# A change to a kernel

A Trainium2 kernel in Tile. Each change is traced through the code before it is run; then its result is given, and at the end why.

## The inputs

From the reference program:

~~~python
D_MODEL = 1024
BATCH = 1
SEQ = 256
DEPTH = 2
N_EVEN = (DEPTH + 1) // 2
N_ODD = DEPTH // 2
A_QK_DIM = 64
A_V_DIM = 2 * A_QK_DIM
A_WIDTH = D_MODEL // 2
A_HEADS = A_WIDTH // A_V_DIM
ROPE_DIM = A_QK_DIM // 4
ROPE_THETA = 500000.0
Q_BLOCK = 128
B_WIDTH = D_MODEL // 2
B_HEADS = 8
B_HEAD_DIM = B_WIDTH // B_HEADS
CONV_WIDTH = 4
LRU_C = 8.0
IN_WIDTH = 3 * A_WIDTH + 2 * B_WIDTH
POOL_WINDOWS = (2, 4, 8, 16)
POOL_GROUPS = len(POOL_WINDOWS)
POOL_GROUP_DIM = D_MODEL // POOL_GROUPS
FFN_DIM = 2816
N_EXPERTS = 8
TOP_K = 2
EXPERT_DIM = 3584
NORM_EPS = 1e-6
SUBLN_EPS = 1e-5
kernel_name = "hybrid_diffattn_rglru_pool_moe"
~~~

The reference program's inputs, by name, type and shape:

~~~text
x: float32 [1, 256, 1024]
ln_mix_even: float32 [1, 1024]
w_in_even: float32 [1, 1024, 2560]
lam_q1: float32 [1, 64]
lam_k1: float32 [1, 64]
lam_q2: float32 [1, 64]
lam_k2: float32 [1, 64]
subln_g: float32 [1, 128]
conv_w: float32 [1, 4, 512]
conv_b: float32 [1, 512]
rg_wa: float32 [1, 8, 64, 64]
rg_ba: float32 [1, 8, 64]
rg_wx: float32 [1, 8, 64, 64]
rg_bx: float32 [1, 8, 64]
rg_lam: float32 [1, 512]
w_out_even: float32 [1, 1024, 1024]
ln_ffn_even: float32 [1, 1024]
ffn_wg: float32 [1, 1024, 2816]
ffn_wu: float32 [1, 1024, 2816]
ffn_wd: float32 [1, 2816, 1024]
ln_mix_odd: float32 [1, 1024]
pool_w: float32 [1, 4, 256, 256]
pool_scale: float32 [1, 1024]
ln_ffn_odd: float32 [1, 1024]
router_w: float32 [1, 1024, 8]
moe_wg: float32 [1, 8, 1024, 3584]
moe_wu: float32 [1, 8, 1024, 3584]
moe_wd: float32 [1, 8, 3584, 1024]
final_g: float32 [1024]
~~~

## The kernel

This version passes the check below. Parts that the changes do not touch are left out, as marked.

~~~python
import math
from contextlib import ExitStack
import numpy as np
import concourse.bass as bass
import concourse.tile as tile
from concourse import mybir
from concourse._compat import with_exitstack
F32 = mybir.dt.float32
F32R = mybir.dt.float32r
BF16 = mybir.dt.bfloat16
I32 = mybir.dt.int32
U32 = mybir.dt.uint32
AF = mybir.ActivationFunctionType
OP = mybir.AluOpType
AX = mybir.AxisListType
P = 128
S = 256
D = 1024
KD = D // P
NT = S // P
W = 2048
H = 4
FFN = 2816
FC = FFN // 256
E = 8
ED = 3584
EC = ED // 256
WINDOWS = (2, 4, 8, 16)
NEG = -1.0e30
RA, RB = 5, 3
MOE0 = 10 + 4 + 3 * FC + 1
LAM_INIT = 0.8 - 0.6 * math.exp(-0.3 * 0)
C_ID, C_MASK, C_TRI, C_ONE, C_IOTA, C_ROPE, C_BAND = 0, 128, 256, 384, 512, 640, 704
NB = 3 * 4 * P
C_END = C_BAND + NB
Q_LNE, Q_LNF, Q_LNO, Q_LNR, Q_SUB, Q_CW, Q_CB, Q_BA, Q_BX, Q_LAM = 0, 8, 16, 24, 32, 33, 49, 53, 57, 61
Q_END = 65
R_OG, R_FG, R_PS, R_LQ = 0, D, 2 * D, 3 * D
R_END = 3 * D + 256
@with_exitstack
def hybrid_kernel(ctx, tc, x, cst, prm, row, gate, rtr, w_in, w_out, w_gu, w_dn, w_pool, m_gu, m_dn, out, dbg=None):
    nc = tc.nc
    act, dve, pool, pe, sp = nc.scalar, nc.vector, nc.gpsimd, nc.tensor, nc.sync
    ctx.enter_context(tc.manual_schedule())
    keep = ctx.enter_context(tc.tile_pool(name="keep", bufs=1))
    raws = ctx.enter_context(tc.tile_pool(name="raws", bufs=RA))
    halves = ctx.enter_context(tc.tile_pool(name="halves", bufs=3))
    ps = ctx.enter_context(tc.tile_pool(name="ps", bufs=1, space=bass.MemoryType.PSUM))
    def bank(tag, name):
        return ps.tile([P, 512], F32, tag=tag, name=name, bufs={"acc": 4, "gu": 3, "tp": 1}[tag])
    def dump(name, ap):
        if dbg is not None and name in dbg:
            nc.sync.dma_start(dbg[name], ap)
    h = keep.tile([P, NT, D], F32, name="h")
    cs = keep.tile([P, C_BAND], F32, name="cs")
    pr = keep.tile([P, Q_END], F32, name="pr")
    act.dma_start(cs[:, 0:P], cst[:, 0:P])
    act.dma_start(pr, prm)
    for t in range(NT):
        sp.dma_start(h[:, t, :], x[t * P:(t + 1) * P, :])
    ident = cs[:, C_ID:C_ID + P]
    order = [("in", w_in[i]) for i in range(10)]
    order += [("out", w_out[i]) for i in range(4)]
    for c in range(FC + 1):
        if c < FC:
            order += [("gu", w_gu[2 * c]), ("gu", w_gu[2 * c + 1])]
        if c > 0:
            order += [("dn", w_dn[c - 1])]
# ... lines 69 to 75 left out
    slots = [raws] * RA
    def load_to(n):
        while at["load"] < min(n, len(order)):
            i = at["load"]
            r = slots[at["slot"] % len(slots)].tile([P, W], F32, tag="raw", name=f"raw{i}")
            at["slot"] += 1
            cut = 2 if i < 2 else 1
            for a in range(cut):
                s_ = slice(a * W // cut, (a + 1) * W // cut)
                sp.dma_start(r[:, s_], order[i][1][:, s_])
            raw[i] = r
            at["load"] += 1
    def split_half(i, a, cut):
        if i >= len(order):
            return
        r = raw[i]
        if a == 0:
            if order[i][0] == "pool":
                v_ = r.rearrange("p (g k c) -> p g k c", g=4, k=2)
                scale = rows_["ps"].rearrange("p (g c) -> p g c", g=4)
                for k in range(2):
                    pool.tensor_tensor(v_[:, :, k, :], v_[:, :, k, :], scale, op=OP.mult)
            split[i] = [halves.tile([P, W], F32R, tag=tag, name=f"{tag}{i}") for tag in ("hi", "lo")]
        hi, lo = split[i]
        s_ = slice(a * W // cut, (a + 1) * W // cut)
        act.activation(hi[:, s_], r[:, s_], AF.Copy)
        dve.tensor_sub(lo[:, s_], r[:, s_], hi[:, s_].bitcast(F32))
        if a == cut - 1:
            del raw[i]
    def run_piece(products, jobs=None, cut=2):
        i = at["piece"]
        at["piece"] += 1
        mms = products(*split.pop(i))
        n = len(mms)
        for q in range(4):
            if q == 0:
                load_to(i + 1 + len(slots))
            if q % (4 // cut) == 0:
                split_half(i + 2, q * cut // 4, cut)
            for job in (jobs or {}).get(q, ()):
                job()
            for dst, l, r, start, stop in mms[q * n // 4:(q + 1) * n // 4]:
                pe.matmul(dst, l, r, start=start, stop=stop)
    def three(lh, ll, rh, rl):
        return ((lh, rh), (ll, rh), (lh, rl))
    def halve(dh, dl, src, scale=None):
        if scale is None:
            act.activation(dh, src, AF.Copy)
            dve.tensor_sub(dl, src, dh.bitcast(F32))
        else:
            act.activation(dh, src, AF.Copy, scale=scale)
            dve.scalar_tensor_tensor(dl, src, scale, dh.bitcast(F32), op0=OP.mult, op1=OP.subtract)
    nwt = keep.tile([P, 2, 8], F32, name="nwt")
    def rstd_of(dst, src, n, eps):
        w = src.shape[-1]
        v_, t_ = nwt[:, 0, 0:w], nwt[:, 1, 0:w]
        dve.tensor_scalar(v_, src, 1.0 / n, eps, op0=OP.mult, op1=OP.add)
        dve.tensor_scalar(dst.bitcast(I32), v_.bitcast(I32), -0.5, float(0x5F3759DF), op0=OP.mult, op1=OP.add)
        for _ in range(3):
            dve.scalar_tensor_tensor(t_, dst, -0.5, dst, op0=OP.mult, op1=OP.mult)
            dve.tensor_mul(t_, t_, v_)
            dve.scalar_tensor_tensor(dst, t_, 1.5, dst, op0=OP.add, op1=OP.mult)
    ssq = keep.tile([P, NT, 4], F32, name="ssq")
    ss2 = keep.tile([P, NT], F32, name="ss2")
    rs = keep.tile([P, NT], F32, name="rs")
    junk = keep.tile([P, D // 2], BF16, name="junk")
    idb = keep.tile([P, P], BF16, name="idb")
    def squares(j, n):
        w = D // n
        for t in range(NT):
            act.activation(junk[:, 0:w], h[:, t, j * w:(j + 1) * w], AF.Square, accum_out=ssq[:, t, j:j + 1])
    def finish_rs(n):
        dve.tensor_reduce(ss2, ssq[:, :, 0:n], axis=AX.X, op=OP.add)
        rstd_of(rs, ss2, D, 1e-6)
    def new_xt(name):
        return [keep.tile([P, KD, S], F32R, tag="x" + p, name=name + p, bufs=2) for p in "hl"]
    def transpose_pair(kk):
        b = bank("gu", f"xt{kk}").rearrange("p (k s) -> p k s", k=2)
        for k2 in range(2):
            for t in range(NT):
                k = 2 * kk + k2
                pe.transpose(b[:, k2, t * P:(t + 1) * P], h[:, t, k * P:(k + 1) * P], ident)
        return b
    def halve_pair(kk, b, dst, gain):
        for k2 in range(2):
            k = 2 * kk + k2
            halve(dst[0][:, k, :], dst[1][:, k, :], b[:, k2, :], gain[:, k:k + 1])
    load_to(RA)
    rows_ = {}
    with tc.tile_pool(name="mix", bufs=1) as mx:
        act.dma_start(cs[:, P:C_BAND], cst[:, P:C_BAND])
        lq = mx.tile([P, 256], F32, name="lq")
        act.dma_start(lq, row[:, R_LQ:R_END].to_broadcast([P, 256]))
        gw = mx.tile([P, 4, 2, P], F32, name="gw")
        act.dma_start(gw, gate)
        xt = new_xt("xm")
        xth, xtl = xt
        for kk in range(4):
            b = transpose_pair(kk)
            halve_pair(kk, b, xt, pr[:, Q_LNE:Q_LNE + 8])
            if kk < 2:
                split_half(0, kk, 2)
        for a in range(2):
            split_half(1, a, 2)
        dg = mx.tile([P, NT, P], F32, name="dg")
        rsr = mx.tile([P, S], F32, name="rsr")
        rs2 = rsr.rearrange("p (o s) -> p o s", o=1).to_broadcast([P, 2, S])
        def rs_row_a():
            for t in range(NT):
                dve.tensor_scalar(dg[:, t, :], ident, rs[:, t:t + 1], None, op0=OP.mult)
        def rs_row_b():
            b = bank("tp", "rsr")
            for t in range(NT):
                pe.matmul(b[:, t * P:(t + 1) * P], cs[:, C_ONE:C_ONE + P], dg[:, t, :], start=True, stop=True)
            act.activation(rsr, b[:, 0:S], AF.Copy)
        maskb = mx.tile([P, NT, 512], BF16, name="maskb")
        xb = mx.tile([P, 4, S + 4], F32, name="xb")
        st = mx.tile([P, 8, 4], F32, name="st")
        lam = pr[:, Q_LAM:Q_LAM + 4]
        z, y, y2, pp, nsp, psp = (st[:, i, :] for i in range(6))
        lv = mx.tile([P, 8], F32, name="lv")
        nlam = lv[:, 5:6]
        gs8 = mx.tile([P, 1], F32, name="gs8")
        def prepare_a():
            pool.memset(xb[:, :, 0:4], 0.0)
            pool.tensor_scalar(y, lam, -1.0, 0.0, op0=OP.mult, op1=OP.max)
            pool.tensor_scalar(z, lam, 0.0, None, op0=OP.max)
            pool.tensor_tensor(z, z, y, op=OP.add)
            act.activation(z, z, AF.Exp, scale=-1.0)
            pool.tensor_tensor(lq[:, 0:128], lq[:, 0:128], lq[:, 128:256], op=OP.mult)
            dve.tensor_reduce(lv[:, 0:2], lq[:, 0:128].rearrange("p (a d) -> p a d", a=2), axis=AX.X, op=OP.add)
            act.activation(lv[:, 2:4], lv[:, 0:2], AF.Exp)
            pool.tensor_scalar(y2, z, 2.0, None, op0=OP.add)
            dve.reciprocal(y2, y2)
        def prepare_b():
            pool.tensor_tensor(z, z, y2, op=OP.mult)
            pool.tensor_tensor(y2, z, z, op=OP.mult)
# ... lines 213 to 226 left out
            for i in range(4):
                pool.tensor_copy(maskb[:, 0, i * P:(i + 1) * P], cs[:, C_MASK:C_MASK + P])
                if i % 2:
                    pool.tensor_copy(maskb[:, 1, i * P:(i + 1) * P], cs[:, C_MASK:C_MASK + P])
        def channels(b):
            def products(hi, lo):
                hi, lo = (w.rearrange("p (k c) -> p k c", k=KD) for w in (hi, lo))
                return [(b[:, c, :], w[:, k, c * P:(c + 1) * P], x_[:, k, :], k == 0 and i == 0, k == KD - 1 and i == 2)
                        for c in range(2) for i, (w, x_) in enumerate(three(hi, lo, xth, xtl)) for k in range(KD)]
            return products
        def tokens(bs, a):
            def products(hi, lo):
                hi, lo = (w.rearrange("p (k c) -> p k c", k=4) for w in (hi, lo))
                return [(bs[t], x_[:, 4 * a + k, t * P:(t + 1) * P], w[:, k, :], 4 * a + k == 0 and i == 0,
                         4 * a + k == KD - 1 and i == 2)
                        for k in range(4) for i, (x_, w) in enumerate(three(xth, xtl, hi, lo)) for t in range(NT)]
            return products
        def ch_bank(nm):
            return bank("acc", nm).rearrange("p (c s) -> p c s", c=2)
        cv = mx.tile([P, 4, S], F32, name="cv")
        qk = mx.tile([P, NT, 2, 512], F32, name="qk")
        v = mx.tile([P, NT, 512], F32, name="v")
        qkT = [mx.tile([P, H, S], F32, name=f"{n}T") for n in "qk"]
        def xb_out(b, pc):
            dve.tensor_tensor(xb[:, 2 * pc:2 * pc + 2, 4:], b, rs2, op=OP.mult)
        def conv(ch):
            act.activation(cv[:, ch, :], xb[:, ch, 4:], AF.Identity, bias=pr[:, Q_CB + ch:Q_CB + ch + 1],
                           scale=pr[:, Q_CW + 12 + ch:Q_CW + 13 + ch])
            for j in range(3):
                i = Q_CW + j * 4 + ch
                dve.scalar_tensor_tensor(cv[:, ch, :], xb[:, ch, 1 + j:1 + j + S], pr[:, i:i + 1], cv[:, ch, :],
                                         op0=OP.mult, op1=OP.add)
        ri = mx.tile([P, 2, 4, S], F32, name="ri")
        gbank = {}
        def gates_a(g, cc):
            b = gbank[g, cc] = bank("gu", f"g{g}{cc}").rearrange("p (c s) -> p c s", c=2)
            for c in range(2):
                pe.matmul(b[:, c, :], gw[:, 2 * cc + c, g, :], cv[:, 2 * cc + c, :], start=True, stop=True)
        def gates_b(g, cc):
            b = gbank[g, cc]
            for c in range(2):
                ch = 2 * cc + c
                bi = (Q_BA, Q_BX)[g] + ch
                act.activation(ri[:, g, ch, :], b[:, c, :], AF.Sigmoid, bias=pr[:, bi:bi + 1])
        la = mx.tile([P, 4, S], F32, name="la")
        th = mx.tile([P, 4, S], F32, name="th")
        a2, rec = ri[:, 0], th
        fl = "p c s -> p (c s)"
        def lru_a():
            for ch in range(4):
                act.activation(la[:, ch, :], ri[:, 0, ch, :], AF.Exp, scale=nsp[:, ch:ch + 1])
                act.activation(th[:, ch, :], ri[:, 0, ch, :], AF.Tanh, scale=psp[:, ch:ch + 1])
            pool.tensor_tensor(cv, cv, ri[:, 1], op=OP.mult)
        def lru_b():
            act.activation(a2, la, AF.Square)
            dve.scalar_tensor_tensor(th.rearrange(fl), a2.rearrange(fl), 1.0, th.rearrange(fl), op0=OP.add, op1=OP.mult)
        def lru_c():
            act.activation(th, th, AF.Sqrt)
            dve.tensor_mul(cv, cv, th)
        def lru_d():
            for ch in range(4):
                dve.tensor_tensor_scan(rec[:, ch, :], la[:, ch, :], cv[:, ch, :], 0.0, op0=OP.mult, op1=OP.add)
        def qk_out(bs, a, t):
            act.activation(qk[:, t, a, :], bs[t], AF.Copy, scale=rs[:, t:t + 1])
        def v_out(bs, t):
            act.activation(v[:, t, :], bs[t], AF.Copy, scale=rs[:, t:t + 1])
        def rope(t, a):
            e_ = (pool, dve)[a]
            r0 = C_ROPE + t * 32
            r_ = mx.tile([P, 2, 8, 16], F32, name="rt", bufs=2)
            q8 = qk[:, t, a, :].rearrange("p (g d) -> p g d", d=64)[:, :, 0:16]
            co = cs[:, r0:r0 + 16].rearrange("p (o c) -> p o c", o=1).to_broadcast([P, 8, 16])
            e_.tensor_tensor(r_[:, 0], q8, co, op=OP.mult)
            for half in range(2):
                sn = cs[:, r0 + 16 + 8 * half:r0 + 24 + 8 * half].rearrange("p (o c) -> p o c", o=1).to_broadcast([P, 8, 8])
                e_.tensor_tensor(r_[:, 1, :, 8 * half:8 * half + 8], q8[:, :, 8 - 8 * half:16 - 8 * half], sn, op=OP.mult)
            e_.tensor_tensor(q8, r_[:, 0], r_[:, 1], op=OP.add)
        qb = {}
        def qkT_a(a, hp):
            b = qb[a, hp] = bank("gu", f"qkT{a}{hp}").rearrange("p (h s) -> p h s", h=2)
            for h2 in range(2):
                for t in range(NT):
                    hd = 2 * hp + h2
                    pe.transpose(b[:, h2, t * P:(t + 1) * P], qk[:, t, a, hd * P:(hd + 1) * P], ident)
        def qkT_b(a, hp):
            (act.copy if hp else dve.tensor_copy)(qkT[a][:, 2 * hp:2 * hp + 2, :], qb[a, hp])
        ws, sb, es = {}, {}, {}
        sm = mx.tile([P, NT, 6, 8], F32, name="sm")
        mxs, nmx, sums, rcp, rat = (sm[:, :, i, :] for i in range(5))
        GROUPS = {0: (0, 0, 4), 1: (1, 0, 2), 2: (1, 2, 2)}
        def scores_a(g):
            t, h0, hs = GROUPS[g]
            nk = (t + 1) * P
            bb = sb[g] = [bank("acc", f"sc{t}{h0}{m}") for m in range(2)]
            for m in range(2):
                pe.matmul(bb[m], idb, maskb[:, t, :], start=True, stop=False)
            for i in range(hs):
                for m in range(2):
                    pe.matmul(bb[m][:, i * nk:(i + 1) * nk], qkT[0][m * 64:(m + 1) * 64, h0 + i, t * P:(t + 1) * P],
                              qkT[1][m * 64:(m + 1) * 64, h0 + i, 0:nk], start=False, stop=i == hs - 1)
        def scores_b(g):
            t, h0, hs = GROUPS[g]
            for m in range(2):
                gs = slice(4 * m + h0, 4 * m + h0 + hs)
                dve.tensor_reduce(mxs[:, t, gs], sb[g][m].rearrange("p (h s) -> p h s", h=hs), axis=AX.X, op=OP.max)
            for m in range(2):
                gs = slice(4 * m + h0, 4 * m + h0 + hs)
                pool.tensor_scalar(nmx[:, t, gs], mxs[:, t, gs], -0.125, None, op0=OP.mult)
        def scores_c(g):
            t, h0, hs = GROUPS[g]
            nk = (t + 1) * P
            for i in range(hs):
                e = es[t, h0 + i] = mx.tile([P, 2, S], F32, name="ex", bufs=4)
                for m in range(2):
                    c = 4 * m + h0 + i
                    act.activation(e[:, m, 0:nk], sb[g][m][:, i * nk:(i + 1) * nk], AF.Exp, bias=nmx[:, t, c:c + 1],
                                   scale=0.125, accum_out=sums[:, t, c:c + 1])
        def scores_d(g):
            t, h0, hs = GROUPS[g]
            nk = (t + 1) * P
            h_a, h_b = slice(h0, h0 + hs), slice(4 + h0, 4 + h0 + hs)
            dve.reciprocal(rcp[:, t, h_b], sums[:, t, h_b])
            dve.reciprocal(rcp[:, t, h_a], sums[:, t, h_a])
            dve.scalar_tensor_tensor(rat[:, t, h_a], sums[:, t, h_a], nlam, rcp[:, t, h_b], op0=OP.mult, op1=OP.mult)
            for hd in range(h0, h0 + hs):
                e = es[t, hd]
                dve.scalar_tensor_tensor(e[:, 0, 0:nk], e[:, 1, 0:nk], rat[:, t, hd:hd + 1], e[:, 0, 0:nk],
                                         op0=OP.mult, op1=OP.add)
        wb = {}
        def weights_a(g):
            t, h0, hs = GROUPS[g]
            b = wb[g] = bank("gu", f"wT{g}")
            n = t + 1
            for i in range(hs):
                for kt in range(n):
                    pe.transpose(b[:, (i * n + kt) * P:(i * n + kt + 1) * P], es[t, h0 + i][:, 0, kt * P:(kt + 1) * P], ident)
        def weights_b(g, eng):
            w_ = ws[g] = mx.tile([P, 512], F32, name=f"wT{g}")
            eng(w_, wb[g])
        ob = {}
        nrm = mx.tile([P, 3, 8], F32, name="nrm")
        def values_a(t):
            o = ob[t] = bank("gu", f"o{t}")
            for hd in range(H):
                g, i = (0, hd) if t == 0 else (1 + hd // 2, hd % 2)
                for kt in range(t + 1):
                    j = i * (t + 1) + kt
                    pe.matmul(o[:, hd * P:(hd + 1) * P], ws[g][:, j * P:(j + 1) * P], v[:, kt, hd * P:(hd + 1) * P],
                              start=kt == 0, stop=kt == t)
        def values_b(t):
            for hd in range(H):
                act.activation(junk[:, 0:P], ob[t][:, hd * P:(hd + 1) * P], AF.Square,
                               accum_out=nrm[:, 0, 4 * t + hd:4 * t + hd + 1])
        def values_c():
            n3 = [nrm[:, i, :].rearrange("p (t h) -> p t h", t=NT) for i in range(3)]
            r0 = rcp[:, :, 0:4]
            dve.tensor_mul(n3[0], n3[0], r0)
            dve.tensor_mul(n3[0], n3[0], r0)
            rstd_of(nrm[:, 1, :], nrm[:, 0, :], P, 1e-5)
            dve.tensor_mul(n3[1], n3[1], r0)
        def values_d(t):
            m = nrm[:, 1, 4 * t:4 * t + 4].rearrange("p (h o) -> p h o", o=1).to_broadcast([P, H, P])
            dve.tensor_tensor(qk[:, t, 0, :].rearrange("p (h d) -> p h d", h=H), ob[t].rearrange("p (h d) -> p h d", h=H),
                              m, op=OP.mult)
        mt = new_xt("mt")
        mth, mtl = mt
        def outT_a(hp):
            b = qb[2, hp] = bank("gu", f"oT{hp}").rearrange("p (h s) -> p h s", h=2)
            for h2 in range(2):
                for t in range(NT):
                    hd = 2 * hp + h2
                    pe.transpose(b[:, h2, t * P:(t + 1) * P], qk[:, t, 0, hd * P:(hd + 1) * P], ident)
        def outT_b(hp):
            halve(mth[:, 2 * hp:2 * hp + 2, :], mtl[:, 2 * hp:2 * hp + 2, :], qb[2, hp], gs8)
        gb = xb[:, :, 4:]
        def gb_a(b, c):
            dve.tensor_tensor(gb[:, c, :], b, rsr, op=OP.mult)
            act.activation(gb[:, c, :], gb[:, c, :], AF.Gelu_apprx_tanh)
        def gb_b(c):
            dve.tensor_mul(rec[:, c, :], rec[:, c, :], gb[:, c, :])
            halve(mth[:, 4 + c, :], mtl[:, 4 + c, :], rec[:, c, :])
        F = lambda f, *a: (lambda: f(*a))
        x0, x1 = ch_bank("x0"), ch_bank("x1")
        run_piece(channels(x0), {1: [F(squares, 0, 2), F(squares, 1, 2)], 2: [F(finish_rs, 2), rs_row_a], 3: [rs_row_b]})
        run_piece(channels(x1), {0: [F(xb_out, x0, 0), prepare_a], 1: [F(conv, 0)], 2: [F(conv, 1), prepare_b]})
        bq = [bank("acc", f"q{t}") for t in range(NT)]
        run_piece(tokens(bq, 0), {0: [F(xb_out, x1, 1)], 1: [F(conv, 2)], 2: [F(conv, 3)], 3: [F(gates_a, 0, 0)]})
        run_piece(tokens(bq, 1), {0: [F(gates_a, 0, 1), F(gates_b, 0, 0)], 1: [F(gates_b, 0, 1), F(gates_a, 1, 0)],
                                  2: [F(gates_a, 1, 1), F(gates_b, 1, 0)], 3: [F(gates_b, 1, 1)]})
        dump("cv", cv)
        bk = [bank("acc", f"k{t}") for t in range(NT)]
        run_piece(tokens(bk, 0), {0: [F(qk_out, bq, 0, 0), F(rope, 0, 0), F(qk_out, bq, 0, 1), F(rope, 1, 0)], 1: [lru_a],
                                  3: [lru_b]})
        run_piece(tokens(bk, 1), {0: [F(qkT_a, 0, 0), lru_c], 1: [F(qkT_a, 0, 1), F(qkT_b, 0, 0)], 2: [F(qkT_b, 0, 1), lru_d]})
        dump("rec", rec)
        bv = [bank("acc", f"v{t}") for t in range(NT)]
        run_piece(tokens(bv, 0), {0: [F(qk_out, bk, 1, 0), F(rope, 0, 1), F(qk_out, bk, 1, 1), F(rope, 1, 1)],
                                  2: [F(qkT_a, 1, 0), F(qkT_a, 1, 1)], 3: [F(qkT_b, 1, 0), F(qkT_b, 1, 1)]})
        run_piece(tokens(bv, 1), {0: [F(scores_a, 0)], 1: [F(scores_b, 0)],
                                  2: [F(scores_c, 0)], 3: [F(scores_a, 1), F(scores_d, 0), F(scores_b, 1)]})
        g0 = ch_bank("g0")
        run_piece(channels(g0), {0: [F(weights_a, 0), F(scores_c, 1), F(v_out, bv, 0),
                                     F(v_out, bv, 1)],
                                 1: [F(weights_b, 0, dve.tensor_copy), F(scores_a, 2), F(scores_d, 1)],
                                 2: [F(scores_b, 2), F(weights_a, 1), F(scores_c, 2), F(values_a, 0)],
                                 3: [F(weights_b, 1, act.copy), F(values_b, 0), F(scores_d, 2), F(weights_a, 2)]})
        g1 = ch_bank("g1")
        run_piece(channels(g1), {0: [F(weights_b, 2, act.copy), F(gb_a, g0[:, 0, :], 0), F(gb_a, g0[:, 1, :], 1), F(values_a, 1)],
                                 1: [F(values_b, 1), F(gb_b, 0), values_c],
                                 2: [F(gb_b, 1), F(values_d, 0), F(values_d, 1)],
                                 3: [F(outT_a, 0), F(outT_a, 1), F(outT_b, 0), F(outT_b, 1), F(gb_a, g1[:, 0, :], 2), F(gb_b, 2)]})
        gb_a(g1[:, 1, :], 3)
        gb_b(3)
        dump("at0", qk[:, 0, 0, :])
    late = ctx.enter_context(tc.tile_pool(name="late", bufs=1))
    rawb = ctx.enter_context(tc.tile_pool(name="rawb", bufs=RB))
    mid_ctx = ExitStack()
    work = mid_ctx.enter_context(tc.tile_pool(name="work", bufs=2))
    xt = new_xt("xf")
    xth, xtl = xt
    def out_products(b):
        def products(hi, lo):
            hi, lo = (w.rearrange("p (k c) -> p k c", k=KD) for w in (hi, lo))
            return [(b[:, t, :], m[:, k, t * P:(t + 1) * P], w[:, k, :], k == 0 and i == 0, k == KD - 1 and i == 2)
                    for t in range(NT) for k in range(KD) for i, (m, w) in enumerate(three(mth, mtl, hi, lo))]
        return products
    def mixed(pc, b):
        hv = h[:, :, pc * 256:(pc + 1) * 256]
        dve.tensor_add(hv, hv, b)
        squares(pc, 4)
    def mixed_t(pc):
        halve_pair(pc, transpose_pair(pc), xt, pr[:, Q_LNF:Q_LNF + 8])
    prev = None
    for pc in range(4):
        b = bank("acc", f"wo{pc}").rearrange("p (t c) -> p t c", t=NT)
        run_piece(out_products(b), {0: [F(mixed, *prev)], 1: [F(mixed_t, prev[0])]} if prev else None)
        prev = (pc, b)
    mixed(*prev)
    def row_of(r0):
        r = late.tile([P, D], F32, tag="row", name=f"row{r0}")
        sp.dma_start(r, row[:, r0:r0 + D].to_broadcast([P, D]))
        return r
    hh = late.tile([P, NT, D], F32R, name="hh")
    hl = late.tile([P, NT, D], F32R, name="hl")
    mid = mid_ctx.enter_context(tc.tile_pool(name="mid", bufs=1))
    rw = mid.tile([P, KD, E], F32, name="rw")
    bah = mid.tile([P, 3, 4, P], F32R, name="bah")
    bal = mid.tile([P, 4, P], F32R, name="bal")
    def load_late():
        sp.dma_start(rw, rtr)
        rows_["ps"] = row_of(R_PS)
        for i in range(2):
            t_ = late.tile([P, (i + 1) * 512], F32, tag="hg", name=f"bnd{i}", bufs=2)
            sp.dma_start(t_, cst[:, C_BAND + 512 * i:C_BAND + 512 * (1 + 2 * i)])
            rows_[i] = t_
    def bands():
        for i in range(2):
            pool.tensor_copy(bah[:, i:1 + 2 * i], rows_[i].rearrange("p (b g s) -> p b g s", g=4, s=P))
        pool.tensor_tensor(bal, rows_[0].rearrange("p (g s) -> p g s", g=4), bah[:, 0].bitcast(F32), op=OP.subtract)
        for k in range(KD):
            pool.tensor_scalar(rw[:, k, :], rw[:, k, :], pr[:, Q_LNR + k:Q_LNR + k + 1], None, op0=OP.mult)
    acc, het = {}, {}
    def gate_up(bs, a):
        def products(hi, lo):
            hi, lo = (w.rearrange("p (k c) -> p k c", k=4) for w in (hi, lo))
            return [(bs[t], x_[:, 4 * a + k, t * P:(t + 1) * P], w[:, k, :], 4 * a + k == 0 and i == 0,
                     4 * a + k == KD - 1 and i == 2)
                    for k in range(4) for t in range(NT) for i, (x_, w) in enumerate(three(xth, xtl, hi, lo))]
        return products
    def down(c):
        def products(hi, lo):
            hi, lo = (w.rearrange("p (k c) -> p k c", k=2) for w in (hi, lo))
            th_, tl_ = het.pop(c)
            if c == 0:
                for n in range(2):
                    for t in range(NT):
                        acc[t, n] = bank("acc", f"dn{t}{n}")
            return [(acc[t, n], x_[:, k, t * P:(t + 1) * P], w[:, k, n * 512:(n + 1) * 512], c == 0 and k == 0 and i == 0,
                     c == FC - 1 and k == 1 and i == 2)
                    for n in range(2) for t in range(NT) for k in range(2) for i, (x_, w) in enumerate(three(th_, tl_, hi, lo))]
        return products
    def hidden_a(c, bs):
        he = het[c] = [work.tile([P, 256], F32, name="he", bufs=3) for t in range(NT)]
        for t in range(NT):
            sg = work.tile([P, 256], F32, name="sg", bufs=2)
            act.activation(sg, bs[t][:, 0:256], AF.Silu, scale=rs[:, t:t + 1])
            dve.scalar_tensor_tensor(he[t], sg, rs[:, t:t + 1], bs[t][:, 256:512], op0=OP.mult, op1=OP.mult)
    def hidden_b(c):
        b = bank("tp", f"heT{c}").rearrange("p (k s) -> p k s", k=2)
        for k2 in range(2):
            for t in range(NT):
                pe.transpose(b[:, k2, t * P:(t + 1) * P], het[c][t][:, k2 * P:(k2 + 1) * P], ident)
        het[c] = b
    def hidden_c(c):
        th_ = work.tile([P, 2, S], F32R, name="heth", bufs=2)
        tl_ = work.tile([P, 2, S], F32R, name="hetl", bufs=2)
        halve(th_, tl_, het[c])
        het[c] = (th_, tl_)
    for c in range(FC):
        bs = [bank("gu", f"gu{c}{t}") for t in range(NT)] if c else None
        jobs = {}
        if c == 0:
            mixed_t(3)
            finish_rs(4)
            dump("h1", h[:, 0, :])
            bs = [bank("gu", f"gu{c}{t}") for t in range(NT)]
            slots += [rawb] * RB
            jobs = {3: [load_late]}
        if c == 2:
            jobs = {1: [bands]}
        run_piece(gate_up(bs, 0), jobs)
        run_piece(gate_up(bs, 1))
        if c > 0:
            run_piece(down(c - 1), {0: [F(hidden_a, c, bs)], 2: [F(hidden_b, c)], 3: [F(hidden_c, c)]})
        else:
            hidden_a(c, bs)
            jobs0 = c
        if c == 0:
            first = (c, bs)
            hidden_b(c)
            hidden_c(c)
    run_piece(down(FC - 1))
    xp = new_xt("xp")
    gain = pr[:, Q_LNO:Q_LNO + 8]
    for n in range(2):
        for t in range(NT):
            hv = h[:, t, n * 512:(n + 1) * 512]
            dve.tensor_add(hv, hv, acc[t, n])
        for kk in (2 * n, 2 * n + 1):
            halve_pair(kk, transpose_pair(kk), xp, gain)
        squares(n, 2)
    finish_rs(2)
    dump("h2", h[:, 0, :])
    pz = {}
    def pool_products(hi, lo):
        hi, lo = (w.rearrange("p (g k c) -> p g k c", g=4, k=2) for w in (hi, lo))
        out = []
        for n in range(2):
            for t in range(NT):
                b = pz[t, n] = bank("acc", f"pw{t}{n}").rearrange("p (g c) -> p g c", g=2)
                out += [(b[:, g2, :], x_[:, 4 * n + 2 * g2 + k2, t * P:(t + 1) * P], w[:, 2 * n + g2, k2, :],
                         k2 == 0 and i == 0, k2 == 1 and i == 2)
                        for g2 in range(2) for k2 in range(2) for i, (x_, w) in enumerate(three(*xp, hi, lo))]
        return out
    def mixed_out(t, n):
        ns = slice(n * 512, (n + 1) * 512)
        halve(hh[:, t, ns], hl[:, t, ns], pz[t, n].rearrange("p g c -> p (g c)"), rs[:, t:t + 1])
# ... lines 574 to 576 left out
    hT = keep.tile([P, KD, S], F32, tag="xh", name="hT", bufs=2)
# ... lines 578 to 593 left out
        for kk in (2 * n, 2 * n + 1):
# ... lines 595 to 603 left out
    rt_ = late.tile([P, 6, NT, E], F32, name="rt_")
    lg, top, cmb, pos, off, tmp8 = (rt_[:, i] for i in range(6))
    idx = late.tile([P, NT, 8], U32, name="idx")
    idf = late.tile([P, NT, 8], F32, name="idf")
    gt = late.tile([P, 4, NT], F32, name="gt")
    oh2 = late.tile([P, NT, E], F32, name="oh2")
    mskb = late.tile([P, NT, E], BF16, name="mskb")
# ... lines 611 to 624 left out
    trib = mid.tile([P, 2, P], BF16, name="trib")
# ... lines 626 to 630 left out
    for t in range(NT):
        hg = late.tile([P, D], F32, tag="hg", name="hg", bufs=2)
# ... lines 633 to 637 left out
    sc4 = late.tile([P, NT, E, 4], F32R, name="sc4")
# ... lines 639 to 658 left out
    work = ctx.enter_context(tc.tile_pool(name="experts", bufs=2))
    selT, xe, scl, sel = {}, {}, {}, {}
    def gather_a(p):
        s_ = sel[p] = work.tile([P, NT, 2, P], F32R, name="sel", bufs=1)
        for t in range(NT):
            for i in range(2):
                dve.tensor_scalar(s_[:, t, i, :], iota, pos[:, t, 2 * p + i:2 * p + i + 1], None, op0=OP.is_equal)
        xe[p] = [v_.rearrange("p k (e s) -> p k e s", e=2) for v_ in new_xt(f"xe{p}")]
    def gather_b(p, kk):
        xh, xl = xe[p]
        b = bank("acc", f"xe{p}{kk}").rearrange("p (k e s) -> p k e s", k=2, e=2)
        for k2 in range(2):
            k = 2 * kk + k2
            for i, (src, t) in enumerate(((hh, 0), (hl, 0), (hh, 1), (hl, 1))):
                pe.matmul(b[:, k2], src[:, t, k * P:(k + 1) * P], sel[p][:, t], start=i == 0, stop=i == 3)
        halve(xh[:, 2 * kk:2 * kk + 2], xl[:, 2 * kk:2 * kk + 2], b)
    def gather_c(p, i):
# ... lines 676 to 681 left out
        selT[e] = work.tile([P, S], F32R, name="selT", bufs=4)
        act.activation(selT[e], b[:, 0:S], AF.Copy)
        s2 = scl[e] = work.tile([P, 8], F32, name="scl", bufs=4)
# ... lines 685 to 688 left out
    def scatter_a(e, n):
        yh = work.tile([P, 512], F32R, name="yh", bufs=2)
        yl = work.tile([P, 512], F32R, name="yl", bufs=2)
        halve(yh, yl, ycc[e][n])
        yparts[e, n] = (yh, yl)
    def scatter_b(e, n, t):
        b = bank("acc", f"sc{e}{t}{n}")
        for i in range(2):
            pe.matmul(b, selT[e][:, t * P:(t + 1) * P], yparts[e, n][i], start=i == 0, stop=i == 1)
        hv = h[:, t, n * 512:(n + 1) * 512]
        dve.tensor_add(hv, hv, b)
    def expert_gate_up(b, e, a):
        def products(hi, lo):
            hi, lo = (w.rearrange("p (k c) -> p k c", k=4) for w in (hi, lo))
            xh, xl = (v_[:, :, e % 2] for v_ in xe[e // 2])
            return [(b, x_[:, 4 * a + k], w[:, k, :], 4 * a + k == 0 and i == 0, 4 * a + k == KD - 1 and i == 2)
                    for k in range(4) for i, (x_, w) in enumerate(three(xh, xl, hi, lo))]
        return products
    def expert_down(n):
        e, c = divmod(n, EC)
        def products(hi, lo):
            hi, lo = (w.rearrange("p (k c) -> p k c", k=2) for w in (hi, lo))
            th_, tl_ = het.pop(n)
            if c == 0:
                ycc[e] = [bank("acc", f"y{e}{i}") for i in range(2)]
            return [(ycc[e][j], x_[:, k, :], w[:, k, j * 512:(j + 1) * 512], c == 0 and k == 0 and i == 0,
                     c == EC - 1 and k == 1 and i == 2)
                    for j in range(2) for k in range(2) for i, (x_, w) in enumerate(three(th_, tl_, hi, lo))]
        return products
    def expert_hidden_a(n, b):
        e = n // EC
        sg = work.tile([P, 256], F32, name="sg", bufs=2)
        he = het[n] = work.tile([P, 256], F32, name="he", bufs=2)
        act.activation(sg, b[:, 0:256], AF.Silu, scale=scl[e][:, 4:5])
        dve.scalar_tensor_tensor(he, sg, scl[e][:, 5:6], b[:, 256:512], op0=OP.mult, op1=OP.mult)
    def expert_hidden_b(n):
        b = bank("tp", f"mt{n}").rearrange("p (k s) -> p k s", k=4)
        for k2 in range(2):
            pe.transpose(b[:, k2, :], het[n][:, k2 * P:(k2 + 1) * P], ident)
        het[n] = b
    def expert_hidden_c(n):
        th_ = work.tile([P, 2, P], F32R, name="heth", bufs=2)
        tl_ = work.tile([P, 2, P], F32R, name="hetl", bufs=2)
        halve(th_, tl_, het[n][:, 0:2, :])
        het[n] = (th_, tl_)
    gather_a(0)
    for kk in range(4):
        gather_b(0, kk)
    slot_scalars()
    for i in range(2):
        gather_c(0, i)
    rows_["fg"] = row_of(R_FG)
    N = E * EC
    for n in range(N):
        e, c = divmod(n, EC)
        jobs = [{}, {}, {}]
        if n:
            jobs[0][0] = [F(expert_hidden_c, n - 1)]
        if c == 1 and e > 0:
            for i, (j, t) in enumerate(((0, 0), (0, 1), (1, 0), (1, 1))):
                jobs[i // 2].setdefault(1 + 2 * (i % 2), []).append(F(scatter_b, e - 1, j, t))
        if e % 2 and e + 1 < E and 5 <= c < 10:
            p = (e + 1) // 2
            if c == 5:
                jobs[1][1] = [F(gather_a, p)]
                jobs[2][2] = [F(gather_b, p, 0)]
            elif c < 9:
                jobs[1][2] = [F(gather_b, p, c - 5)]
# ... lines 757 to 759 left out
        b = bank("gu", f"mg{n}")
        run_piece(expert_gate_up(b, e, 0), jobs[0], 1)
        run_piece(expert_gate_up(b, e, 1), jobs[1], 1)
        jobs[2][0] = [F(expert_hidden_a, n, b)]
        jobs[2].setdefault(3, []).append(F(expert_hidden_b, n))
        if n:
            run_piece(expert_down(n - 1), jobs[2], 1)
            if c == 0:
                for j in range(2):
                    scatter_a(e - 1, j)
        else:
            expert_hidden_a(n, b)
            expert_hidden_b(n)
    expert_hidden_c(N - 1)
    run_piece(expert_down(N - 1), None, 1)
    for j in range(2):
        scatter_a(E - 1, j)
    for j in range(2):
        for t in range(NT):
            scatter_b(E - 1, j, t)
    for n in range(2):
        squares(n, 2)
    finish_rs(2)
    for t in range(NT):
        hg = late.tile([P, D], F32, tag="hg", name="hg", bufs=2)
# ... lines 785 to 799 left out
    src, dst = np.arange(S)[:, None], np.arange(S)[None, :]
# ... lines 801 to 808 left out
def cols(a, n):
    return np.asarray(a).reshape(n, P).T
def rows(w, k):
    kt = w.shape[0] // P
    return w.reshape(kt // k, k, P, w.shape[1]).transpose(0, 2, 1, 3).reshape(kt // k, P, -1)
def layout(i):
# ... lines 815 to 819 left out
    row = np.concatenate([g["ln_ffn_odd"].ravel(), g["final_g"].ravel(), g["pool_scale"].ravel(),
                          g["lam_q1"].ravel(), g["lam_q2"].ravel(), g["lam_k1"].ravel(), g["lam_k2"].ravel()])[None]
    gate = np.zeros((P, 4, 2, P), np.float32)
    for n, w in enumerate((g["rg_wa"][0], g["rg_wx"][0])):
        for c in range(4):
            for k in range(2):
                gate[64 * k:64 * k + 64, c, n, 64 * k:64 * k + 64] = w[2 * c + k]
    wi = g["w_in_even"][0]
    q, k, v, xb, gb = (wi[:, 512 * n:512 * n + 512] for n in range(5))
    half = lambda w: [rows(w[:, n:n + 256], 8) for n in range(0, w.shape[1], 256)]
    w_in = np.concatenate(half(xb) + [rows(w, 4) for w in (q, k, v)] + half(gb), 0)
    w_out = np.concatenate(half(g["w_out_even"][0]), 0)
    def pair(a, b):
        n = a.shape[-1] // 256
        both = np.stack([a.reshape(2, 4, P, n, 256), b.reshape(2, 4, P, n, 256)], 4)
        return both.transpose(3, 0, 2, 1, 4, 5).reshape(2 * n, P, W)
    w_gu = pair(g["ffn_wg"][0], g["ffn_wu"][0])
    w_dn = rows(g["ffn_wd"][0], 2)
    w_pool = g["pool_w"][0].reshape(4, 2, P, 256).transpose(2, 0, 1, 3).reshape(1, P, W)
    m_gu = np.concatenate([pair(g["moe_wg"][0, e], g["moe_wu"][0, e]) for e in range(E)], 0)
    m_dn = rows(g["moe_wd"][0].reshape(E * ED, D), 2)
    rtr = g["router_w"][0].reshape(KD, P, E).transpose(1, 0, 2)
    r = {"x": g["x"][0], "cst": constants(), "prm": prm, "row": row, "gate": gate, "rtr": rtr, "w_in": w_in,
         "w_out": w_out, "w_gu": w_gu, "w_dn": w_dn, "w_pool": w_pool, "m_gu": m_gu, "m_dn": m_dn}
    return {k: np.ascontiguousarray(v) for k, v in r.items()}
def kernel(**inputs):
# ... lines 846 to 849 left out
    for name, a in layout(inputs).items():
        arrays[f"in_{name}"] = a
        args.append(nc.dram_tensor(f"in_{name}", a.shape, mybir.dt.from_np(a.dtype), kind="ExternalInput").ap())
    o = nc.dram_tensor("out_0", (S, D), F32, kind="ExternalOutput").ap()
# ... lines 854 to 858 left out
~~~

## The check

Each version is built for the chip and then run in the instruction-level simulator with its race detector on. The run must end, and the outputs must be finite and agree with the reference within bounds. A version can fail by a data race, a semaphore race, a deadlock, NaN or inf, wrong values, a read of memory that it has not written, or a refusal by the build. The simulator fills memory that was never written with NaN and refuses most reads of bytes that still belong to an earlier tile. Tile gives a tile its slot at its first write; tiles of one tag take their slots in the order in which the code first writes them, while other ready work may be reordered; a deadlock over slots is found when the kernel is built.

## Change 1, to the kernel above

~~~diff
--- before.py
+++ after.py
@@ -59,6 +59,9 @@
     for t in range(NT):
         sp.dma_start(h[:, t, :], x[t * P:(t + 1) * P, :])
     ident = cs[:, C_ID:C_ID + P]
+    warm = keep.tile([P, 2], F32, name="warm")
+    pool.memset(warm, 0.0)
+    act.activation(warm, warm, AF.Copy)
     order = [("in", w_in[i]) for i in range(10)]
     order += [("out", w_out[i]) for i in range(4)]
     for c in range(FC + 1):
@@ -99,7 +102,7 @@
         hi, lo = split[i]
         s_ = slice(a * W // cut, (a + 1) * W // cut)
         act.activation(hi[:, s_], r[:, s_], AF.Copy)
-        dve.tensor_sub(lo[:, s_], r[:, s_], hi[:, s_].bitcast(F32))
+        (pool if a and i < 14 else dve).tensor_tensor(lo[:, s_], r[:, s_], hi[:, s_].bitcast(F32), op=OP.subtract)
         if a == cut - 1:
             del raw[i]
     def run_piece(products, jobs=None, cut=2):
@@ -110,10 +113,10 @@
         for q in range(4):
             if q == 0:
                 load_to(i + 1 + len(slots))
+            for job in (jobs or {}).get(q, ()):
+                job()
             if q % (4 // cut) == 0:
                 split_half(i + 2, q * cut // 4, cut)
-            for job in (jobs or {}).get(q, ()):
-                job()
             for dst, l, r, start, stop in mms[q * n // 4:(q + 1) * n // 4]:
                 pe.matmul(dst, l, r, start=start, stop=stop)
     def three(lh, ll, rh, rl):
@@ -160,21 +163,27 @@
         for k2 in range(2):
             k = 2 * kk + k2
             halve(dst[0][:, k, :], dst[1][:, k, :], b[:, k2, :], gain[:, k:k + 1])
-    load_to(RA)
+    load_to(2)
     rows_ = {}
     with tc.tile_pool(name="mix", bufs=1) as mx:
-        act.dma_start(cs[:, P:C_BAND], cst[:, P:C_BAND])
+        sp.dma_start(cs[:, P:C_BAND], cst[:, P:C_BAND])
+        load_to(3)
         lq = mx.tile([P, 256], F32, name="lq")
-        act.dma_start(lq, row[:, R_LQ:R_END].to_broadcast([P, 256]))
+        sp.dma_start(lq, row[:, R_LQ:R_END].to_broadcast([P, 256]))
+        load_to(4)
         gw = mx.tile([P, 4, 2, P], F32, name="gw")
-        act.dma_start(gw, gate)
+        sp.dma_start(gw, gate)
+        load_to(RA)
         xt = new_xt("xm")
         xth, xtl = xt
+        bs = [transpose_pair(kk) for kk in range(2)]
         for kk in range(4):
-            b = transpose_pair(kk)
-            halve_pair(kk, b, xt, pr[:, Q_LNE:Q_LNE + 8])
-            if kk < 2:
-                split_half(0, kk, 2)
+            if kk == 2:
+                split_half(0, 0, 2)
+            if kk > 1:
+                bs.append(transpose_pair(kk))
+            halve_pair(kk, bs[kk], xt, pr[:, Q_LNE:Q_LNE + 8])
+        split_half(0, 1, 2)
         for a in range(2):
             split_half(1, a, 2)
         dg = mx.tile([P, NT, P], F32, name="dg")
@@ -406,37 +415,51 @@
             dve.tensor_mul(rec[:, c, :], rec[:, c, :], gb[:, c, :])
             halve(mth[:, 4 + c, :], mtl[:, 4 + c, :], rec[:, c, :])
         F = lambda f, *a: (lambda: f(*a))
+        late_jobs = {}
         x0, x1 = ch_bank("x0"), ch_bank("x1")
-        run_piece(channels(x0), {1: [F(squares, 0, 2), F(squares, 1, 2)], 2: [F(finish_rs, 2), rs_row_a], 3: [rs_row_b]})
-        run_piece(channels(x1), {0: [F(xb_out, x0, 0), prepare_a], 1: [F(conv, 0)], 2: [F(conv, 1), prepare_b]})
+        run_piece(channels(x0), {2: [F(squares, 0, 2)], 3: [F(squares, 1, 2)]})
+        run_piece(channels(x1), {0: [F(finish_rs, 2)], 1: [rs_row_a], 2: [rs_row_b], 3: [F(xb_out, x0, 0)]})
         bq = [bank("acc", f"q{t}") for t in range(NT)]
-        run_piece(tokens(bq, 0), {0: [F(xb_out, x1, 1)], 1: [F(conv, 2)], 2: [F(conv, 3)], 3: [F(gates_a, 0, 0)]})
-        run_piece(tokens(bq, 1), {0: [F(gates_a, 0, 1), F(gates_b, 0, 0)], 1: [F(gates_b, 0, 1), F(gates_a, 1, 0)],
-                                  2: [F(gates_a, 1, 1), F(gates_b, 1, 0)], 3: [F(gates_b, 1, 1)]})
+        run_piece(tokens(bq, 0), {0: [prepare_a, F(conv, 0)], 1: [F(conv, 1)], 2: [F(xb_out, x1, 1)], 3: [F(conv, 2), prepare_b]})
+        run_piece(tokens(bq, 1), {0: [F(conv, 3)], 1: [F(gates_a, 0, 0)], 2: [F(gates_a, 0, 1), F(gates_b, 0, 0)],
+                                  3: [F(gates_b, 0, 1)]})
         dump("cv", cv)
         bk = [bank("acc", f"k{t}") for t in range(NT)]
-        run_piece(tokens(bk, 0), {0: [F(qk_out, bq, 0, 0), F(rope, 0, 0), F(qk_out, bq, 0, 1), F(rope, 1, 0)], 1: [lru_a],
-                                  3: [lru_b]})
-        run_piece(tokens(bk, 1), {0: [F(qkT_a, 0, 0), lru_c], 1: [F(qkT_a, 0, 1), F(qkT_b, 0, 0)], 2: [F(qkT_b, 0, 1), lru_d]})
+        run_piece(tokens(bk, 0), {0: [F(qk_out, bq, 0, 0), F(rope, 0, 0), F(qk_out, bq, 0, 1), F(rope, 1, 0), F(gates_a, 1, 0)],
+                                  1: [F(gates_a, 1, 1), F(gates_b, 1, 0)], 2: [F(gates_b, 1, 1)], 3: [lru_a]})
+        run_piece(tokens(bk, 1), {0: [F(qkT_a, 0, 0)], 1: [F(qkT_a, 0, 1), F(qkT_b, 0, 0)], 2: [F(qkT_b, 0, 1)], 3: [lru_b]})
+        g0, g1 = ch_bank("g0"), ch_bank("g1")
+        run_piece(channels(g0), {0: [F(qk_out, bk, 1, 0), F(rope, 0, 1), F(qk_out, bk, 1, 1), F(rope, 1, 1)], 1: [lru_c],
+                                 3: [lru_d]})
         dump("rec", rec)
+        run_piece(channels(g1), {0: [F(gb_a, g0[:, 0, :], 0), F(gb_a, g0[:, 1, :], 1), F(qkT_a, 1, 0)],
+                                 1: [F(qkT_a, 1, 1), F(qkT_b, 1, 0)], 2: [F(qkT_b, 1, 1), F(gb_b, 0), F(gb_b, 1)],
+                                 3: [F(scores_a, 0)]})
         bv = [bank("acc", f"v{t}") for t in range(NT)]
-        run_piece(tokens(bv, 0), {0: [F(qk_out, bk, 1, 0), F(rope, 0, 1), F(qk_out, bk, 1, 1), F(rope, 1, 1)],
-                                  2: [F(qkT_a, 1, 0), F(qkT_a, 1, 1)], 3: [F(qkT_b, 1, 0), F(qkT_b, 1, 1)]})
-        run_piece(tokens(bv, 1), {0: [F(scores_a, 0)], 1: [F(scores_b, 0)],
-                                  2: [F(scores_c, 0)], 3: [F(scores_a, 1), F(scores_d, 0), F(scores_b, 1)]})
-        g0 = ch_bank("g0")
-        run_piece(channels(g0), {0: [F(weights_a, 0), F(scores_c, 1), F(v_out, bv, 0),
-                                     F(v_out, bv, 1)],
-                                 1: [F(weights_b, 0, dve.tensor_copy), F(scores_a, 2), F(scores_d, 1)],
-                                 2: [F(scores_b, 2), F(weights_a, 1), F(scores_c, 2), F(values_a, 0)],
-                                 3: [F(weights_b, 1, act.copy), F(values_b, 0), F(scores_d, 2), F(weights_a, 2)]})
-        g1 = ch_bank("g1")
-        run_piece(channels(g1), {0: [F(weights_b, 2, act.copy), F(gb_a, g0[:, 0, :], 0), F(gb_a, g0[:, 1, :], 1), F(values_a, 1)],
-                                 1: [F(values_b, 1), F(gb_b, 0), values_c],
-                                 2: [F(gb_b, 1), F(values_d, 0), F(values_d, 1)],
-                                 3: [F(outT_a, 0), F(outT_a, 1), F(outT_b, 0), F(outT_b, 1), F(gb_a, g1[:, 0, :], 2), F(gb_b, 2)]})
-        gb_a(g1[:, 1, :], 3)
-        gb_b(3)
+        run_piece(tokens(bv, 0), {0: [F(gb_a, g1[:, 0, :], 2), F(gb_a, g1[:, 1, :], 3), F(scores_b, 0)],
+                                  1: [F(scores_c, 0), F(scores_a, 1), F(gb_b, 2), F(gb_b, 3)], 2: [F(scores_b, 1), F(scores_d, 0)],
+                                  3: [F(scores_c, 1), F(weights_a, 0)]})
+        run_piece(tokens(bv, 1), {0: [F(scores_a, 2), F(weights_b, 0, dve.tensor_copy), F(scores_d, 1)],
+                                  1: [F(scores_b, 2), F(weights_a, 1)],
+                                  2: [F(scores_c, 2), F(weights_b, 1, act.copy)], 3: [F(scores_d, 2)]})
+        late_jobs[0] = {0: [F(v_out, bv, 0), F(v_out, bv, 1), F(weights_a, 2)], 1: [F(weights_b, 2, act.copy), F(values_a, 0)],
+                        2: [F(values_a, 1), F(values_b, 0)], 3: [F(values_b, 1), values_c]}
+        late_jobs[1] = {1: [F(values_d, 0), F(values_d, 1)], 2: [F(outT_a, 0), F(outT_a, 1)], 3: [F(outT_b, 0), F(outT_b, 1)]}
+        acc, het = {}, {}
+        def out_products(pc):
+            def products(hi, lo):
+                hi, lo = (w.rearrange("p (k c) -> p k c", k=2) for w in (hi, lo))
+                if pc == 0:
+                    for n in range(2):
+                        for t in range(NT):
+                            acc[t, n] = bank("acc", f"wo{t}{n}")
+                k0 = (4, 6, 0, 2)[pc]
+                return [(acc[t, n], m[:, k0 + k, t * P:(t + 1) * P], w[:, k, n * 512:(n + 1) * 512],
+                         pc == 0 and k == 0 and i == 0, pc == 3 and k == 1 and i == 2)
+                        for n in range(2) for t in range(NT) for k in range(2) for i, (m, w) in enumerate(three(mth, mtl, hi, lo))]
+            return products
+        for pc in range(2):
+            run_piece(out_products(pc), late_jobs[pc])
         dump("at0", qk[:, 0, 0, :])
     late = ctx.enter_context(tc.tile_pool(name="late", bufs=1))
     rawb = ctx.enter_context(tc.tile_pool(name="rawb", bufs=RB))
@@ -444,24 +467,17 @@
     work = mid_ctx.enter_context(tc.tile_pool(name="work", bufs=2))
     xt = new_xt("xf")
     xth, xtl = xt
-    def out_products(b):
-        def products(hi, lo):
-            hi, lo = (w.rearrange("p (k c) -> p k c", k=KD) for w in (hi, lo))
-            return [(b[:, t, :], m[:, k, t * P:(t + 1) * P], w[:, k, :], k == 0 and i == 0, k == KD - 1 and i == 2)
-                    for t in range(NT) for k in range(KD) for i, (m, w) in enumerate(three(mth, mtl, hi, lo))]
-        return products
-    def mixed(pc, b):
-        hv = h[:, :, pc * 256:(pc + 1) * 256]
-        dve.tensor_add(hv, hv, b)
-        squares(pc, 4)
-    def mixed_t(pc):
-        halve_pair(pc, transpose_pair(pc), xt, pr[:, Q_LNF:Q_LNF + 8])
-    prev = None
-    for pc in range(4):
-        b = bank("acc", f"wo{pc}").rearrange("p (t c) -> p t c", t=NT)
-        run_piece(out_products(b), {0: [F(mixed, *prev)], 1: [F(mixed_t, prev[0])]} if prev else None)
-        prev = (pc, b)
-    mixed(*prev)
+    def add_half(n, t):
+        hv = h[:, t, n * 512:(n + 1) * 512]
+        dve.tensor_add(hv, hv, acc[t, n])
+    def norm_pair(kk, gain, dst):
+        halve_pair(kk, transpose_pair(kk), dst, gain)
+    run_piece(out_products(2))
+    lnf = pr[:, Q_LNF:Q_LNF + 8]
+    run_piece(out_products(3), {2: [F(add_half, 0, 0)], 3: [F(add_half, 0, 1)]})
+    norm_pair(0, lnf, xt)
+    norm_pair(1, lnf, xt)
+    squares(0, 2)
     def row_of(r0):
         r = late.tile([P, D], F32, tag="row", name=f"row{r0}")
         sp.dma_start(r, row[:, r0:r0 + D].to_broadcast([P, D]))
@@ -485,7 +501,6 @@
         pool.tensor_tensor(bal, rows_[0].rearrange("p (g s) -> p g s", g=4), bah[:, 0].bitcast(F32), op=OP.subtract)
         for k in range(KD):
             pool.tensor_scalar(rw[:, k, :], rw[:, k, :], pr[:, Q_LNR + k:Q_LNR + k + 1], None, op0=OP.mult)
-    acc, het = {}, {}
     def gate_up(bs, a):
         def products(hi, lo):
             hi, lo = (w.rearrange("p (k c) -> p k c", k=4) for w in (hi, lo))
@@ -522,38 +537,32 @@
         tl_ = work.tile([P, 2, S], F32R, name="hetl", bufs=2)
         halve(th_, tl_, het[c])
         het[c] = (th_, tl_)
+    slots += [rawb] * RB
     for c in range(FC):
-        bs = [bank("gu", f"gu{c}{t}") for t in range(NT)] if c else None
+        bs = [bank("gu", f"gu{c}{t}") for t in range(NT)]
         jobs = {}
         if c == 0:
-            mixed_t(3)
-            finish_rs(4)
-            dump("h1", h[:, 0, :])
-            bs = [bank("gu", f"gu{c}{t}") for t in range(NT)]
-            slots += [rawb] * RB
-            jobs = {3: [load_late]}
+            add_half(1, 0)
+            add_half(1, 1)
+            jobs = {1: [F(norm_pair, 2, lnf, xt), load_late], 2: [F(norm_pair, 3, lnf, xt)], 3: [F(squares, 1, 2)]}
+        if c == 1:
+            jobs = {0: [F(hidden_a, 0, prev)], 2: [F(hidden_b, 0)], 3: [F(hidden_c, 0)]}
         if c == 2:
             jobs = {1: [bands]}
         run_piece(gate_up(bs, 0), jobs)
-        run_piece(gate_up(bs, 1))
+        run_piece(gate_up(bs, 1), {0: [F(finish_rs, 2)]} if c == 0 else None)
         if c > 0:
             run_piece(down(c - 1), {0: [F(hidden_a, c, bs)], 2: [F(hidden_b, c)], 3: [F(hidden_c, c)]})
-        else:
-            hidden_a(c, bs)
-            jobs0 = c
-        if c == 0:
-            first = (c, bs)
-            hidden_b(c)
-            hidden_c(c)
-    run_piece(down(FC - 1))
+        prev = bs
+    dump("h1", h[:, 0, :])
+    run_piece(down(FC - 1), {2: [F(add_half, 0, 0)], 3: [F(add_half, 0, 1)]})
     xp = new_xt("xp")
     gain = pr[:, Q_LNO:Q_LNO + 8]
+    add_half(1, 0)
+    add_half(1, 1)
+    for kk in range(4):
+        norm_pair(kk, gain, xp)
     for n in range(2):
-        for t in range(NT):
-            hv = h[:, t, n * 512:(n + 1) * 512]
-            dve.tensor_add(hv, hv, acc[t, n])
-        for kk in (2 * n, 2 * n + 1):
-            halve_pair(kk, transpose_pair(kk), xp, gain)
         squares(n, 2)
     finish_rs(2)
     dump("h2", h[:, 0, :])
@@ -742,7 +751,9 @@
     for n in range(N):
         e, c = divmod(n, EC)
         jobs = [{}, {}, {}]
-        if n:
+        if n == 1:
+            jobs[0] = {0: [F(expert_hidden_a, 0, prev)], 2: [F(expert_hidden_b, 0)], 3: [F(expert_hidden_c, 0)]}
+        elif n:
             jobs[0][0] = [F(expert_hidden_c, n - 1)]
         if c == 1 and e > 0:
             for i, (j, t) in enumerate(((0, 0), (0, 1), (1, 0), (1, 1))):
@@ -767,9 +778,7 @@
             if c == 0:
                 for j in range(2):
                     scatter_a(e - 1, j)
-        else:
-            expert_hidden_a(n, b)
-            expert_hidden_b(n)
+        prev = b
     expert_hidden_c(N - 1)
     run_piece(expert_down(N - 1), None, 1)
     for j in range(2):
@@ -827,8 +836,8 @@
     wi = g["w_in_even"][0]
     q, k, v, xb, gb = (wi[:, 512 * n:512 * n + 512] for n in range(5))
     half = lambda w: [rows(w[:, n:n + 256], 8) for n in range(0, w.shape[1], 256)]
-    w_in = np.concatenate(half(xb) + [rows(w, 4) for w in (q, k, v)] + half(gb), 0)
-    w_out = np.concatenate(half(g["w_out_even"][0]), 0)
+    w_in = np.concatenate(half(xb) + [rows(w, 4) for w in (q, k)] + half(gb) + [rows(v, 4)], 0)
+    w_out = rows(g["w_out_even"][0], 2)[[2, 3, 0, 1]]
     def pair(a, b):
         n = a.shape[-1] // 256
         both = np.stack([a.reshape(2, 4, P, n, 256), b.reshape(2, 4, P, n, 256)], 4)
~~~

### Trace

1. Diff inventory, in order.
 - `warm`: new keep tile [P, 2] F32, written by pool, then by act.
 - `split_half`: the second half of `lo` moves to pool for i < 14.
 - `run_piece`: the jobs now precede `split_half`.
 - Prologue: `load_to(2)`, `(3)`, `(4)`, `(RA)` alternate with sp DMAs of `cs`, `lq` and `gw`; two "gu" transpose banks are written up front.
 - Mixer schedule: g0/g1 move before v, and the tags acc, gu and ex get a new order.
 - Output projection: four "acc" banks, k0 = (4, 6, 0, 2), partly inside `mix`.
 - FFN and MoE: `hidden_a(0)` is deferred, and `add_half` and `norm_pair` appear.
 - Layout: `w_in` order and `w_out` chunks change.

2. `warm`: does anything read it unwritten? `pool.memset(warm, 0.0)` precedes the act copy. Space peaks late. keep is about 45,428 B (8192 + 2816 + 260 + 1392 + 32768). raws is 40,960 and halves 49,152. late with its printed tiles is about 29,568, rawb 24,576, work 13,312 and mid 8,960. The sum is 211,956 against about 212,800. The mix phase gives 135,540 + 71,364 = 206,904. Both include the new 8 bytes (32 if padded), the only growth, so the about 850 left covers it on the printed tiles.

3. Pool split: `pool.tensor_tensor(lo[:, s_], r[:, s_], hi[:, s_].bitcast(F32), op=OP.subtract)` has only SBUF operands. An F32R output from pool also occurs in `bal`. The index range 1024:2048 is disjoint from the DVE half, and the act write of `hi` precedes it. Legal and ordered.

4. Jobs before split: halves has 3 buffers per tag. Piece i splits i+2 into the slot of i-1, whose matmuls were issued in the previous piece. No job reads split i+2. Loads: piece 0 loads raw5 into raw0's slot, and raw0 was split in the prologue. Piece 13 leaves load = 19. With 8 slots, piece 14 loads 19 to 22; raw19 and raw20 reuse raw14 and raw15, split in pieces 12 and 13. This closes.

5. Prologue banks: gu holds pairs 0, 1 and 2. Pair 3 needs pair 0 released, and `halve_pair(0)` was issued first. `ident` uses `cs[:, 0:P]`, which keeps its act DMA.

6. Weight order: `w_in` is now xb(2), q(2), k(2), gb(2), v(2), and the pieces run x0, x1, q, q, k, k, g0, g1, v, v. `rows(w_out, 2)` is (4, P, 2048). Index [2, 3, 0, 1] gives first k-tiles 4, 6, 0, 2, equal to `k0`. Values agree.

7. Pieces 0 to 6: squares (p0 q2, q3), `finish_rs` p1 q0, `rs_row_a` q1, `rs_row_b` q2, `xb_out(x0)` q3. `prepare_a` zeroes `xb[:, :, 0:4]` in p2 q0, just before `conv(0)`. `xb_out(x1)` at p2 q2 precedes `conv(2)`, and `conv(3)` precedes `gates_a(0, 1)`. `prepare_b` (partly left out) at p2 q3 precedes `lru_a` at p4 q3, which needs `nsp`. `lru_c` reads `th` before `lru_d` overwrites it as `rec`.

8. acc tag: x0 x1 q0 q1, then k0 k1 after `xb_out`. g0 g1 come after `qk_out(bq)`. sc group 0 (p7 q3) comes after `qk_out(bk)` in p6. v0 v1 come after `gb_a(g1)` at p8 q0, issued ahead of the matmuls. sc group 1 at p8 q1 follows `scores_c(0)`, and group 2 at p9 q0 follows `scores_c(1)`. The four wo banks of p10 follow `v_out` and `scores_c(2)`. Never more than four are live.

9. ex tag, 4 buffers: group 0 writes four tiles at p8 q1. Group 1 appears in `3: [F(scores_c, 1), F(weights_a, 0)]`, so its first tile needs es[0,0] released, yet the last reader, `weights_a(0)`, comes later in the code. Is this a cycle? ACT stands at `scores_c(1)` and needs PE to run `weights_a(0)`. PE ahead of that has the v matmuls of q0 to q2, whose halves were split in p6, and `scores_a(1)`, whose banks need the earlier `scores_c(0)`. The transposes need `scores_d(0)` on DVE. DVE ahead has `gb_b` and `scores_b(1)`, neither of which needs a later ACT instruction. The wT0 bank reuses a gu slot whose qkT copies are done. PE therefore reaches `weights_a(0)` and frees the slots. No engine-level cycle exists. Only a builder insisting on strict global code order under `manual_schedule` would refuse it, and the stated rule lets other ready work go ahead.

10. Group 2 takes es[0,2] and es[0,3], both read by `weights_a(0)` before `scores_c(2)` at p9 q2. That order is plain.

11. gu in p9 to p11: wT1 is read by `weights_b(1)`, wT2 at p10 q1, o0 and o1 are held until `values_d` at p11 q1, and `outT_a` follows at q2. `v_out` at p10 q0 precedes `values_a(0)`. `scores_d(2)` at p9 q3 precedes `weights_a(2)`. mth[4:8] is written by `gb_b` in p7 and p8 before p10; mth[0:4] at p11 q3, before p12.

12. p13: 24 matmuls in order n, t, k, i, six per quarter. `add_half(0, 0)` at q2 follows bank (t0, n0), finished in q0; `add_half(0, 1)` at q3 follows q1. `stop` is set with pc == 3, k == 1, i == 2, so the sums are complete. `down(FC - 1)` has the same 24-step order.

13. FFN c = 0: `norm_pair` 0 and 1 fill k = 0..3 before `gate_up(bs, 0)` reads them. Pairs 2 and 3 land at q1 and q2, before piece 15 reads k = 4..7. gu has bs twice plus one transpose bank; pair 3 waits for pair 2's halve, issued earlier. `finish_rs(2)` follows both squares. At c = 1, `hidden_a(0, prev)` at q0 frees the old banks before gu11 needs a slot. `hidden_c(0)` at q3 precedes `het.pop(0)` in `down(0)`. he has 3 buffers: the fourth tile follows `hidden_b(0)`.

14. Tag "xh": xm, mt, xf, xp. xf first written after p13 reuses xm, last read in p9. xp reuses mt, last read in p13.

15. MoE n = 1: hidden a, b and c of 0 run in quarters 0, 2 and 3 of the first piece, before `expert_down(0)` pops het[0]. `prev = b` was bound at n = 0. Bank mg1 is a different gu slot.

16. Weighing: no wrong index, unwritten read or over-full tag was found. The riskiest new access is the ex slot reuse by `scores_c(1)` ahead of `weights_a(0)`; it closes because `scores_d(0)` is issued in q2 and PE waits on nothing behind `scores_c(1)`. The forecast is a pass, with a build-time deadlock over that slot as the main residual risk.

Verdict before the run: it passes the check (chance of passing: 66 in 100).

### Result

The version passed the check.

## Why change 1 passed

A near version read memory that it had not written, or went out of bounds:

~~~text
RuntimeError: Attempt to read data for sbuf tensor xb_158 (id: 32) accessed memory that's partially uninitialized
~~~

From that version to this one:

~~~diff
--- before.py
+++ after.py
@@ -421,5 +421,5 @@
         run_piece(channels(x1), {0: [F(finish_rs, 2)], 1: [rs_row_a], 2: [rs_row_b], 3: [F(xb_out, x0, 0)]})
         bq = [bank("acc", f"q{t}") for t in range(NT)]
-        run_piece(tokens(bq, 0), {0: [F(conv, 0), prepare_a], 1: [F(conv, 1)], 2: [F(xb_out, x1, 1)], 3: [F(conv, 2), prepare_b]})
+        run_piece(tokens(bq, 0), {0: [prepare_a, F(conv, 0)], 1: [F(conv, 1)], 2: [F(xb_out, x1, 1)], 3: [F(conv, 2), prepare_b]})
         run_piece(tokens(bq, 1), {0: [F(conv, 3)], 1: [F(gates_a, 0, 0)], 2: [F(gates_a, 0, 1), F(gates_b, 0, 0)],
                                   3: [F(gates_b, 0, 1)]})
~~~

The easiest place to break is the head of `xb`. `conv` reads `xb[:, ch, 1 + j:1 + j + S]` for j = 0, 1, 2, so it starts at columns 1, 2 and 3. `xb_out` writes only `xb[:, 2 * pc:2 * pc + 2, 4:]`. Columns 1 to 3 come solely from `pool.memset(xb[:, :, 0:4], 0.0)`, the first instruction of `prepare_a`.

Change 1 moves both jobs into one quarter of the first q piece, as `0: [prepare_a, F(conv, 0)]`. `run_piece` calls the jobs in list order, so the memset is recorded before the first tap, and the dependency tracker can make DVE wait for Pool.

The near version differs only in `[F(conv, 0), prepare_a]`. There the taps of channel 0 are recorded ahead of the memset, no earlier write of those columns exists to wait for, and the simulator reports that a read of `xb_158` is "partially uninitialized": columns from 4 on written, the head not. The message does not name the instruction; the likely one is the j = 0 tap of `conv(0)`. The rule comes from the code and the message: dependencies follow the order in which instructions are recorded.

The other reordered places, `w_out` with `k0 = (4, 6, 0, 2)` and the "ex" slots before `weights_a(0)`, also ran clean.

On a chip. No chip run of this version is shown, and a pass in the simulator leaves that open.

The trace in hindsight. The forecast was right. Step 7 decided it: "`prepare_a` zeroes `xb[:, :, 0:4]` in p2 q0, just before `conv(0)`". The final step ranked the "ex" slots as riskiest instead.

Step 2 is false at "Both include the new 8 bytes": 8192 + 2816 + 260 + 1392 + 32768 counts only the older keep tiles, so `warm` adds 8 bytes to each sum. Its late sum is also not the peak: the printed tiles of the "experts" pool take 22,656 B against 22,272 for work and mid, so the printed total is 212,348 with `warm`, and about 400 B are left rather than about 850. The words "the only growth" hold, since no other new tile is printed, and the conclusion that the growth fits stands.

The result settles the doubt of step 9: the build found no deadlock when `scores_c(1)` was recorded before `weights_a(0)`. Step 7 rested partly on left-out lines of `prepare_b`, and step 2 on printed tiles only.

To carry over. When jobs are reordered inside a quarter, check that a memset of padding columns is recorded before the first shifted read of them, since the main write does not cover the padding.
